# A change to a kernel

A Trainium2 kernel in Tile for eight cores. Each change is traced through the code before it is run; then its result is given, and at the end why.

## The inputs

From the reference program:

~~~python
D_MODEL = 1024
BATCH = 1
SEQ = 512
DEPTH = 2
HEAD_DIM = 64
A_Q_HEADS = 8
A_KV_HEADS = 2
A_GROUP = A_Q_HEADS // A_KV_HEADS
A_WINDOW = 128
A_BLOCK = 128
B_HEADS = 8
GRID_W = 64
NA_KH = 8
NA_KW = 16
RET_HEADS = 8
RET_DK = D_MODEL // RET_HEADS
RET_DV = 2 * D_MODEL // RET_HEADS
RET_CHUNK = 128
D_FF = 4 * D_MODEL
N_EVEN = (DEPTH + 1) // 2
N_ODD = DEPTH // 2
EVEN_SPLITS = (A_Q_HEADS * HEAD_DIM, A_KV_HEADS * HEAD_DIM, A_KV_HEADS * HEAD_DIM,
               B_HEADS * HEAD_DIM, B_HEADS * HEAD_DIM, B_HEADS * HEAD_DIM)
EVEN_IN = sum(EVEN_SPLITS)
EVEN_MIX = (A_Q_HEADS + B_HEADS) * HEAD_DIM
ODD_SPLITS = (RET_HEADS * RET_DK, RET_HEADS * RET_DK, RET_HEADS * RET_DV, RET_HEADS * RET_DV)
ODD_IN = sum(ODD_SPLITS)
ODD_MIX = RET_HEADS * RET_DV
RMS_EPS = 1e-6
GN_EPS = 1e-5
kernel_name = 'hybrid_swa_natten_retention_encoder'
_drawn_inputs = setup_float32
def setup_float32(seed: int = 0) -> dict:
    key = jax.random.key(0)
    ks = jax.random.split(key, 20)
    f32 = jnp.float32
    def nrm(k, shape, scale):
        return jax.random.normal(k, shape, f32) * scale
    def gain(k, shape):
        return 1.0 + 0.02 * jax.random.normal(k, shape, f32)
    hr = jnp.arange(RET_HEADS, dtype=f32)
    gamma = 1.0 - 2.0 ** (-5.0 - hr)
    base_logit = jnp.log(gamma) - jnp.log1p(-gamma)
    return {
        'x': nrm(ks[0], (BATCH, SEQ, D_MODEL), 1.0),
        'attn_norm_e': gain(ks[1], (N_EVEN, D_MODEL)),
        'w_in_e': nrm(ks[2], (N_EVEN, D_MODEL, EVEN_IN), D_MODEL ** -0.5),
        'q_norm_a': gain(ks[3], (N_EVEN, HEAD_DIM)),
        'k_norm_a': gain(ks[4], (N_EVEN, HEAD_DIM)),
        'sink_a': nrm(ks[5], (N_EVEN, A_Q_HEADS), 0.5),
        'q_norm_b': gain(ks[6], (N_EVEN, HEAD_DIM)),
        'k_norm_b': gain(ks[7], (N_EVEN, HEAD_DIM)),
        'rpb_b': nrm(ks[8], (N_EVEN, B_HEADS, 2 * NA_KH - 1, 2 * NA_KW - 1), 0.02),
        'w_out_e': nrm(ks[9], (N_EVEN, EVEN_MIX, D_MODEL), EVEN_MIX ** -0.5),
        'ret_norm_o': gain(ks[10], (N_ODD, D_MODEL)),
        'w_in_o': nrm(ks[11], (N_ODD, D_MODEL, ODD_IN), D_MODEL ** -0.5),
        'decay_fwd_o': base_logit[None] + nrm(ks[12], (N_ODD, RET_HEADS), 0.05),
        'decay_bwd_o': base_logit[None] + nrm(ks[13], (N_ODD, RET_HEADS), 0.05),
        'ret_gn_o': gain(ks[14], (N_ODD, ODD_MIX)),
        'w_out_o': nrm(ks[15], (N_ODD, ODD_MIX, D_MODEL), ODD_MIX ** -0.5),
        'mlp_norm': gain(ks[16], (DEPTH, D_MODEL)),
        'w_mlp_in': nrm(ks[17], (DEPTH, D_MODEL, D_FF), D_MODEL ** -0.5),
        'w_mlp_out': nrm(ks[18], (DEPTH, D_FF, D_MODEL), D_FF ** -0.5),
    }
def setup_float32(seed=0):
    import zlib
    import numpy as np
    out = dict(_drawn_inputs(seed))
    spreads = {}
    factors = {'attn_norm_e': 6.672,
     'q_norm_a': 8.0,
     'k_norm_a': 8.0,
     'sink_a': 8.0,
     'q_norm_b': 8.0,
     'k_norm_b': 8.0,
     'rpb_b': 8.0,
     'ret_norm_o': 3.334,
     'ret_gn_o': 22.415,
     'mlp_norm': 7.427}
    for name, (base, spread) in spreads.items():
        noise = np.random.default_rng([zlib.crc32(name.encode()), seed]).standard_normal(out[name].shape)
        drawn = base * np.exp(spread * noise) if base else spread * noise
        out[name] = __import__('jax').numpy.asarray(drawn.astype(out[name].dtype))
    for name, factor in factors.items():
        out[name] = (out[name] * factor).astype(out[name].dtype)
    return out
def setup_inputs():
    return {k: jnp.asarray(v).astype(jnp.bfloat16) for k, v in setup_float32(0).items()}
~~~

## The kernel

This version passes the check below.

~~~python
import math
import ml_dtypes
import numpy as np
import concourse.bass as bass
from concourse import mybir
BF = mybir.dt.bfloat16
FH = mybir.dt.float16
F32 = mybir.dt.float32
AF = mybir.ActivationFunctionType
OP = mybir.AluOpType
AX = mybir.AxisListType
GROUP = [list(range(8))]
NEG = -1e30
def input_shard_spec():
    c = ("core_a", "core_b", "hbm")
    return {
        "sink_a": (None, c),
        "rpb_b": (None, c, None, None),
        "decay_fwd_o": (None, c),
        "decay_bwd_o": (None, c),
        "ret_gn_o": (None, c),
        "w_mlp_in": (None, None, c),
        "w_mlp_out": (None, c, None),
        "w_out_o": (None, c, None),
    }
def _tables():
    p = np.arange(128)[:, None]
    rel = np.arange(384)[None, :] - 128 - p
    alibi = np.stack([np.where(np.abs(rel) <= 128, -(2.0 ** -(h + 1)) * np.abs(rel), NEG) for h in range(8)])
    cl = (127 - np.arange(128)) % 16
    masks = []
    for t, w0 in enumerate((0, 8, 24, 32)):
        c = 16 * t + cl
        cs = np.clip(c - 8, 0, 48)
        kc = w0 + np.arange(32)
        ok = (kc[None] >= cs[:, None]) & (kc[None] < cs[:, None] + 16)
        masks.append(np.broadcast_to(np.where(ok, 0.0, NEG)[:, None, :], (128, 8, 32)))
    masks = np.stack(masks, 1).reshape(128, 1024)
    return alibi.astype(ml_dtypes.bfloat16), masks.astype(ml_dtypes.bfloat16)
W0 = (0, 8, 24, 32)
WOFF = (16, 8, 8, 0)
def kernel(tc, ins, outs):
    nc = tc.nc
    alibi_np, masks_np = _tables()
    alibi_d = nc.inline_tensor(alibi_np, name="alibi_d")
    masks_d = nc.inline_tensor(masks_np, name="masks_d")
    rp_d = nc.dram_tensor("rp_scratch", [15, 16, 48], BF)
    x = ins["x"][0]
    out = outs[0][0]
    def after(dma, ins):
        info = mybir.DependencyInfo(mybir.DependencyClass.Sync, mybir.DependencyReason.DATA)
        tc.add_manual_dep(dma.ins, ins.ins.name, info, reason="pace the weight loads")
    sb = tc.sbuf_pool(name="sb", bufs=1)
    wk = tc.sbuf_pool(name="wk", bufs=2)
    pmm = tc.psum_pool(name="pmm", bufs=4)
    ptp = tc.psum_pool(name="ptp", bufs=2)
    pac = tc.psum_pool(name="pac", bufs=2)
    with sb as sb, wk as wk, pmm as pmm, ptp as ptp, pac as pac:
        T = lambda shape, dt, name: sb.tile(shape, dt, name=name)
        early_ctx = tc.sbuf_pool(name="early", bufs=1)
        early = early_ctx.__enter__()
        TE = lambda shape, dt, name: early.tile(shape, dt, name=name)
        mm = lambda: pmm.tile([128, 512], F32, name="mm")
        acc512 = lambda: pac.tile([128, 512], F32, name="ac")
        acc_tile = lambda: acc512()[:, 0:256].rearrange("p (k t) -> p k t", t=32)
        V, S, P, G = nc.vector, nc.scalar, nc.tensor, nc.gpsimd
        act = S.activation
        xs = TE([128, 4, 1024], BF, "xs")
        def load_x(n, eng):
            eng.dma_start(out=xs[:, n, :], in_=x[n * 128:(n + 1) * 128, :])
        load_x(0, nc.sync)
        load_x(2, nc.sync)
        load_x(3, nc.sync)
        gsA = T([8, 128], BF, "gsA")
        gsQ = T([2, 128], BF, "gsQ")
        gsB = T([26, 128], BF, "gsB")
        rps = T([15, 64], BF, "rps")
        scal = T([128, 3], BF, "scal")
        fold = lambda nm: ins[nm].rearrange("o (k p) -> (o k) p", p=128)
        V.memset(rps[:], 0.0)
        S.dma_start(out=gsA[:], in_=fold("attn_norm_e"))
        load_x(1, S)
        S.preload_act_table_set("natural_log_exp_and_others")
        sq128 = lambda dt, nm: T([128, 128], dt, nm)
        ident, flip, blk, o1024, o256, identh = (sq128(FH if nm == "identh" else BF, nm)[:] for nm in ("ident", "flip", "blk", "o1024", "o256", "identh"))
        idi = TE([128, 2, 128], F32, "idi")
        G.iota(idi[:, 0], [[1, 128]], base=0, channel_multiplier=-1, allow_small_or_imprecise_dtypes=True)
        G.iota(idi[:, 1], [[1, 128]], base=-127, channel_multiplier=1, allow_small_or_imprecise_dtypes=True)
        pid = nc.sync.partition_id()
        G.dma_start(out=rps[:, 16:47], in_=ins["rpb_b"][0, 0])
        for r0, a, b in ((0, "q_norm_a", "q_norm_b"), (1, "k_norm_a", "k_norm_b")):
            G.dma_start(out=gsQ[r0:r0 + 1, 0:64], in_=ins[a][:, :])
            G.dma_start(out=gsQ[r0:r0 + 1, 64:128], in_=ins[b][:, :])
        kA = TE([128, 512], FH, "kA")
        kB = TE([128, 512], FH, "kB")
        G.memset(kA[64:128, :], 0.0)
        G.memset(kB[0:64, :], 0.0)
        vA = TE([128, 4, 128], BF, "vA")
        vB = TE([128, 8, 128], BF, "vB")
        G.memset(vA[:, :, 64:128], 0.0)
        G.memset(vB[:, :, 0:64], 0.0)
        wrp = TE([128, 8, 48], BF, "wrp")
        base = rp_d[:, :, :]
        win = TE([128, 8, 384], BF, "win")
        w_in = ins["w_in_e"][0].rearrange("(k p) n -> p k n", p=128)
        kv = (pid >> 2) * 64
        def load_win(c):
            for i, off in list(enumerate((pid * 64, 768 + pid * 64, 512 + kv, 1280 + pid * 64, 640 + kv, 1792 + pid * 64)))[2 * c:2 * c + 2]:
                nc.sync.dma_start(out=win[:, :, i * 64:(i + 1) * 64], in_=w_in[:, :, bass.ds(off, 64)])
        load_win(0)
        rwin = bass.AP(rps[:].tensor, rps[:].offset, [rps[:].ap[0], [1, 16], [1, 48]])
        nc.sync.dma_start(out=rp_d[:, :, :], in_=rwin)
        load_win(1)
        load_win(2)
        ali = TE([128, 384], BF, "ali")
        nc.sync.dma_start(out=ali[:], in_=alibi_d[bass.ds(pid, 1), :, :].rearrange("o p n -> (o p) n"))
        nc.sync.dma_start(out=scal[:, 0:1], in_=ins["sink_a"][0:1, 0:1].partition_broadcast(128))
        msk = TE([128, 4, 8, 32], BF, "msk")
        nc.sync.dma_start(out=msk[:], in_=masks_d[:, :].rearrange("p (t r c) -> p t r c", t=4, r=8))
        src = bass.AP(base.tensor, 0, [[48, 128], [768, 8], [1, 48]])
        wrp_dma = nc.sync.dma_start(out=wrp[:], in_=src)
        xo = TE([64, 1024], BF, "xo")
        nc.sync.dma_start(out=xo[:], in_=x[bass.ds(pid * 64, 64), :])
        for i, nm in ((1, "decay_fwd_o"), (2, "decay_bwd_o")):
            nc.sync.dma_start(out=scal[:, i:i + 1], in_=ins[nm][0:1, 0:1].partition_broadcast(128))
        for r0, nr, nm in ((0, 8, "ret_norm_o"), (8, 16, "mlp_norm"), (24, 2, "ret_gn_o")):
            nc.sync.dma_start(out=gsB[r0:r0 + nr, :], in_=fold(nm))
        wo = T([128, 8, 1024], BF, "wo")
        w_oe = ins["w_out_e"][0].rearrange("(g r p) n -> g p r n", g=2, p=64)
        for g in range(2):
            dma = nc.sync.dma_start(out=wo[g * 64:(g + 1) * 64, :, :], in_=w_oe[g])
            after(dma, wrp_dma)
        w1, w2 = [None, None], [None, None]
        def load_mlp(l, w12):
            w1v = w12[:, 0:4, :].rearrange("p a (b n) -> p (a b) n", n=512)
            w2v = w12[:, 4:8, :]
            w1[l] = w1v
            w2[l] = w2v
            s1 = ins["w_mlp_in"][l].rearrange("(k p) n -> p k n", p=128)
            s2 = ins["w_mlp_out"][l].rearrange("(k p) n -> p k n", p=128)
            return [
                *(nc.sync.dma_start(out=w1v[:, 4 * i:4 * i + 4], in_=s1[:, 4 * i:4 * i + 4]) for i in range(2)),
                *(nc.sync.dma_start(out=w2v[:, 2 * i:2 * i + 2], in_=s2[:, 2 * i:2 * i + 2]) for i in range(2)),
            ]
        load_mlp(0, sb.tile([128, 8, 1024], BF, name="w12a", tag="w12a"))
        wio_b = T([128, 8, 768], BF, "wio")
        w_io = ins["w_in_o"][0].rearrange("(k p) n -> p k n", p=128)
        woo = T([128, 2, 1024], BF, "woo")
        def load_wio(c0, n, off):
            return nc.sync.dma_start(out=wio_b[:, :, c0:c0 + n], in_=w_io[:, :, bass.ds(off, n)])
        load0 = [
            load_wio(0, 128, pid * 128),
            load_wio(128, 128, 1024 + pid * 128),
            load_wio(256, 256, 2048 + pid * 256),
            load_wio(512, 256, 4096 + pid * 256),
            nc.sync.dma_start(out=woo[:], in_=ins["w_out_o"][0].rearrange("(c p) n -> p c n", p=128)),
        ]
        part = [T([128, 8, 8, 32], BF, f"part{h}") for h in range(2)]
        prec = [T([128, 8, 8, 32], BF, f"prec{h}") for h in range(2)]
        oa = [T([128, 8, 32], BF, f"oa{h}") for h in range(2)]
        orcm = T([128, 2, 8, 32], BF, "orcm")
        orc = [orcm[:, h] for h in range(2)]
        o2 = [T([128, 2, 256], BF, f"o2{h}") for h in range(2)]
        xg = [[T([128, 8, 32], FH if a == 1 else BF, f"xg{a}{h}") for h in range(2)] for a in range(2)]
        xga = [[T([128, 8, 8, 32], FH if a == 1 else BF, f"xga{a}{h}") for h in range(2)] for a in range(2)]
        fo = T([64, 1024], BF, "fo")
        class Ctx:
            pass
        C = Ctx()
        def open_cc(shared):
            C.ctx = tc.collective(replica_groups=GROUP, shared_outs=shared, sems=20)
            C.cc = C.ctx.__enter__()
            C.sems = list(C.cc.sems)
        def close_cc():
            C.ctx.__exit__(None, None, None)
        open_cc([s[:] for s in (*prec, orcm, *xga[0], *xga[1])])
        def a2a(dst, src, pat):
            s = C.sems.pop(0)
            inc = C.cc.remote_dma_broadcast_einops(dst, src, remote_sem=s, rearrange=pat)
            C.cc.wait_inc(s, inc, acquire=[dst])
        def gather(dst, src, pat):
            s = C.sems.pop(0)
            inc = C.cc.remote_dma_broadcast_einops(dst, src, remote_sem=s, repeat=pat)
            C.cc.wait_inc(s, inc, acquire=[dst])
        order_ctx = tc.manual_schedule(engines={mybir.EngineType.PE, mybir.EngineType.DVE, mybir.EngineType.Activation, mybir.EngineType.Pool})
        order_ctx.__enter__()
        eps6 = T([128, 1], F32, "eps6")
        V.memset(eps6[:], 1e-6)
        V.tensor_scalar(ident, idi[:, 0], 0.0, None, op0=OP.is_equal)
        V.tensor_scalar(identh, idi[:, 0], 0.0, None, op0=OP.is_equal)
        V.tensor_scalar(flip, idi[:, 1], 0.0, None, op0=OP.is_equal)
        V.memset(o1024, 1.0 / 1024)
        V.memset(o256, 1.0 / 256)
        one = T([128, 128], BF, "one")[:]
        V.memset(one, 1.0)
        V.memset(blk, 0.0)
        for i in (0, 64):
            V.memset(blk[i:i + 64, i:i + 64], 1.0 / 64)
        eps5 = T([128, 1], F32, "eps5")
        V.memset(eps5[:], 1e-5)
        c80 = T([128, 1], F32, "c80")
        V.memset(c80[:], 80.0)
        lnk = T([128, 1], F32, "lnk")
        V.memset(lnk[:], -0.5 * math.log(128.0))
        gcA = T([128, 8], F32, "gcA")
        gcQ = T([128, 2], F32, "gcQ")
        gq = T([128, 1], F32, "gq")[:]
        gcol = T([128, 26], F32, "gcol")
        def gains(stage, n, dst, mul=1.0):
            gps = ptp.tile([128, 64], BF, name="tp")
            P.transpose(gps[:, 0:n], stage[:], ident[0:n, 0:n])
            V.tensor_scalar(dst[:], gps[:, 0:n], mul, None, op0=OP.mult)
        xT = TE([128, 8, 512], FH, "xT")
        ss = T([128, 4], F32, "ss")
        rs = T([128, 4], F32, "rs")
        E = T([128, 4], F32, "E")
        dE = TE([128, 4, 128], BF, "dE")
        gA = gcA[:].unsqueeze(2).to_broadcast([128, 8, 128])
        def x_sq(n):
            junk = wk.tile([128, 1024], BF, name="junk", bufs=1)
            act(junk[:], xs[:, n, :], AF.Square, accum_out=ss[:, n:n + 1])
        def x_eps(hh):
            ns = slice(2 * hh, 2 * hh + 2)
            G.tensor_scalar(E[:, ns], ss[:, ns], 1e-6 / 1024 / 256, 1e-12 / 256, op0=OP.mult, op1=OP.add)
            for n in (2 * hh, 2 * hh + 1):
                V.tensor_scalar(dE[:, n, :], ident, E[:, n:n + 1], None, op0=OP.mult)
        def msk_add(ts):
            for t in ts:
                G.tensor_tensor(msk[:, t], wrp[:, :, WOFF[t]:WOFF[t] + 32], msk[:, t], OP.add)
        def e_bcast(ps, n, stop):
            P.matmul(ps, one, dE[:, n, :], start=True, stop=stop, skip_group_check=True)
        qT = TE([128, 512], FH, "qT")
        vT = TE([128, 512], BF, "vT")
        hs = lambda hh: slice(256 * hh, 256 * hh + 256)
        pq = [[mm()[:, 0:256] for _ in range(2)] for _ in range(2)]
        sqs, rqs = {}, {}
        def MM(b, hh):
            for k in range(8):
                P.matmul(pq[b][hh], win[:, k, b * 128:(b + 1) * 128], xT[:, k, hs(hh)], start=k == 0, stop=k == 7, skip_group_check=True)
        def SQ(b, hh):
            sqs[b, hh] = wk.tile([128, 256], BF, name="qsq")
            act(sqs[b, hh][:], pq[b][hh], AF.Square)
        def SS(hh):
            ms = ptp.tile([128, 2, 256], F32, name="tp")
            for b in range(2):
                for c in range(2):
                    e_bcast(ms[:, b, 128 * c:128 * c + 128], 2 * hh + c, False)
                P.matmul(ms[:, b], blk, sqs[b, hh][:], start=False, stop=True, skip_group_check=True)
            rqs[hh] = (wk.tile([128, 2, 256], F32, name="rq"), ms)
        def LE(hh):
            rq, ms = rqs[hh]
            act(rq[:], ms[:], AF.Ln)
            act(rq[:], rq[:], AF.Exp, scale=-0.5)
        def FQ(hh):
            V.scalar_tensor_tensor(qT[:, hs(hh)], pq[0][hh], gq, rqs[hh][0][:, 0, :], OP.mult, OP.mult)
        def FA(hh):
            V.tensor_tensor(kA[0:64, hs(hh)], pq[1][hh][0:64], rqs[hh][0][0:64, 1, :], OP.mult)
        def FB(hh):
            V.tensor_tensor(kB[64:128, hs(hh)], pq[1][hh][64:128], rqs[hh][0][64:128, 1, :], OP.mult)
        vps = acc512()
        def warm(n, ps=None):
            ps = mm()[:, 0:128] if ps is None else ps[:, 0:128]
            for _ in range(n):
                P.matmul(ps, ident, ident, start=True, stop=True)
        sk, lam, l1 = (T([128, 2], F32, nm) for nm in ("sk", "lam", "l1"))
        nlb = T([128, 1], F32, "nlb")
        def decay1():
            V.tensor_copy(sk[:], scal[:, 1:3])
            V.scalar_tensor_tensor(l1[:], sk[:], -1.0, sk[:], OP.mult, OP.max)
            V.tensor_scalar(lam[:], sk[:], 0.0, None, op0=OP.min)
            act(l1[:], l1[:], AF.Exp, scale=-1.0)
            act(l1[:], l1[:], AF.Ln, bias=1.0)
        def decay2():
            V.tensor_tensor(lam[:], lam[:], l1[:], OP.subtract)
            V.tensor_scalar(nlb[:], lam[:, 1:2], -1.0, None, op0=OP.mult)
        def MV(hh, k0, k1):
            for k in range(k0, k1):
                P.matmul(vps[:, hs(hh)], win[:, k, 256:384], xT[:, k, hs(hh)], start=k == 0, stop=k == 7, skip_group_check=True)
        tps = {}
        def x_t(n):
            tp = tps[n] = ptp.tile([128, 8, 128], BF, name="tp")
            for k in range(8):
                P.transpose(tp[:, k, :], xs[:, n, k * 128:(k + 1) * 128], ident)
        def x_evac(n):
            xc = xT[:, :, n * 128:(n + 1) * 128]
            V.tensor_tensor(xc, tps[n][:], gA, OP.mult)
        rsb = TE([128, 512], F32, "rsb")
        def RSB():
            ps = acc512()
            for n in range(4):
                e_bcast(ps[:, 128 * n:128 * n + 128], n, True)
            def fin():
                act(rsb[:], ps[:], AF.Ln, scale=1e6)
                act(rsb[:], rsb[:], AF.Exp, scale=-0.5)
            return fin
        wps = acc512()
        warm(8, wps)
        x_t(0)
        gains(gsA, 8, gcA, 1.0 / 16)
        for n in range(4):
            x_sq(n)
        warm(5, wps)
        x_evac(0)
        x_t(1)
        warm(2, wps)
        x_evac(1)
        x_t(2)
        x_evac(2)
        x_t(3)
        x_evac(3)
        MM(0, 0)
        gains(gsQ, 2, gcQ)
        x_eps(0)
        V.tensor_scalar(gq, gcQ[:, 0:1], gcQ[:, 1:2], 0.125, op0=OP.mult, op1=OP.mult)
        x_eps(1)
        SQ(0, 0)
        MM(1, 0)
        SQ(1, 0)
        SS(0)
        LE(0)
        MM(0, 1)
        SQ(0, 1)
        FQ(0)
        FA(0)
        msk_add((0, 1))
        MM(1, 1)
        SQ(1, 1)
        SS(1)
        qB = TE([128, 4, 8, 16], FH, "qB")
        kBr = kB[:].rearrange("p (r c) -> p r c", c=64)
        acc = [acc_tile() for _ in range(2)]
        started = [False, False]
        tiles = []
        for n in range(4):
            lo, hi = max(0, n - 1), min(4, n + 2)
            N = (hi - lo) * 128
            c0 = (lo - (n - 1)) * 128
            tiles.append(dict(A=True, n=n, lo=lo, N=N, q=qT[:, n * 128:(n + 1) * 128], k=kA[:, lo * 128:hi * 128], bias=[(ident, ali[:, c0:c0 + N])]))
        for t in range(4):
            bias = [(flip, msk[:, t].rearrange("p r c -> p (r c)"))]
            tiles.append(dict(A=False, t=t, N=256, q=qB[:, t].rearrange("p r c -> p (r c)"), k=kBr[:, :, W0[t]:W0[t] + 32], bias=bias))
        def scores(d):
            N = d["N"]
            n1 = N + 1 if d["A"] else N
            sc = d["sc"] = mm()[:, 0:n1]
            P.matmul(sc[:, 0:N], d["q"], d["k"], start=True, stop=False, skip_group_check=True)
            for perm, b in d["bias"]:
                P.matmul(sc[:, 0:N], perm, b, start=False, stop=False, skip_group_check=True)
            if d["A"]:
                P.matmul(sc[:, N:n1], ident, scal[:, 0:1], start=False, stop=True, skip_group_check=True)
        def soft(d):
            n1 = d["sc"].shape[-1]
            negm = wk.tile([128, 1], F32, name="negm")
            V.tensor_reduce(negm[:], d["sc"], AX.X, OP.max, negate=True)
            d["p"] = wk.tile([128, 400], FH, name="p", bufs=3)
            d["sm"] = wk.tile([128, 1], F32, name="sm")
            act(d["p"][:, 0:n1], d["sc"], AF.Exp, bias=negm[:], accum_out=d["sm"][:])
        def norm_t(d):
            ri = wk.tile([128, 1], F32, name="ri")
            V.reciprocal(ri[:], d["sm"][:])
            dg = wk.tile([128, 128], FH, name="dg")
            V.tensor_scalar(dg[:], identh, ri[:], None, op0=OP.mult)
            J = d["N"] // 128
            tp = d["tp"] = ptp.tile([128, 3, 128], F32, name="tp")
            for _ in range(d.get("warm", 0)):
                P.matmul(tp[:, 0, :], identh, identh, start=True, stop=True)
            for j in range(J):
                P.matmul(tp[:, j, :], d["p"][:, j * 128:(j + 1) * 128], dg[:], start=True, stop=True)
        def evac(d):
            J = d["N"] // 128
            tp = d["tp"]
            d["pT"] = wk.tile([128, 3, 128], FH, name="pT", bufs=5)
            act(d["pT"][:, 0:J, :], tp[:, 0:J, :], AF.Copy)
        def pv1(h, lhsT, rhs, outap):
            P.matmul(outap, lhsT, rhs, start=not started[h], stop=False, skip_group_check=True)
            started[h] = True
        def pv(d):
            pT = d["pT"]
            if d["A"]:
                n = d["n"]
                for j in range(d["N"] // 128):
                    for h in range(2):
                        pv1(h, vA[:, d["lo"] + j, :], pT[:, j, :].rearrange("p (r c) -> p r c", c=64)[:, :, h * 32:(h + 1) * 32], acc[h][:, 2 * n:2 * n + 2, :])
            else:
                t = d["t"]
                h = t // 2
                for j in range(2):
                    pv1(h, vB[:, t * 2 + j, :], pT[:, j, :], acc[h][:, :, 16 * (t % 2):16 * (t % 2) + 16])
                if t % 2 == 1:
                    V.tensor_copy(oa[h][:], acc[h][:])
                    a2a(orc[h], oa[h][:], "R p S f -> S p R f")
        vW = TE([128, 4, 8, 32], BF, "vW")
        di = T([128, 25, 32], F32, "di")
        xr0 = T([128, 8, 64], BF, "xr0")
        vt = {}
        def v_evac():
            V.tensor_tensor(vT[:], vps[:], rsb[:], OP.mult)
            vTr = vT[:].rearrange("p (r c) -> p r c", c=64)
            for t in range(4):
                G.tensor_copy(vW[:, t], vTr[:, :, W0[t]:W0[t] + 32])
            for a in range(4):
                G.iota(di[a * 32:(a + 1) * 32], [[32, 25], [1, 32]], base=-(64 * a + 288), channel_multiplier=-1, allow_small_or_imprecise_dtypes=True)
        def vA_t():
            tp = pmm.tile([128, 8, 128], BF, name="vtp", tag="mm")
            for n in range(4):
                P.transpose(tp[:, n, :], vT[:, n * 128:(n + 1) * 128], ident)
            V.tensor_copy(vA[:, :, 0:64], tp[:, 0:4, 0:64])
        def vB_t():
            tp = vt[1] = pmm.tile([128, 8, 128], BF, name="vtp", tag="mm")
            for t in range(4):
                for hf in range(2):
                    P.transpose(tp[:, t * 2 + hf, :], vW[:, t, 4 * hf:4 * hf + 4, :].rearrange("p r c -> p (r c)"), ident)
        def vB_evac():
            V.tensor_copy(vB[:, :, 64:128], vt[1][:, :, 64:128])
        def residual():
            gains(gsB, 26, gcol)
            xrp = ptp.tile([128, 8, 64], BF, name="tp")
            for k in range(8):
                P.transpose(xrp[:, k, :], xo[:, k * 128:(k + 1) * 128], ident[0:64, 0:64])
            act(xr0[:], xrp[:], AF.Copy)
        s_, f_, n_, e_, p_ = (lambda i, g=g: g(tiles[i]) for g in (scores, soft, norm_t, evac, pv))
        for i in range(3, 6):
            tiles[i]["warm"] = 4
        s_(0)
        MV(0, 0, 4)
        rsb_fin = RSB()
        MV(0, 4, 8)
        LE(1)
        f_(0)
        FQ(1)
        G.tensor_copy(qB[:], qT[:].rearrange("p (r t c) -> p t r c", t=4, c=16))
        msk_add((2, 3))
        FA(1)
        rsb_fin()
        s_(1)
        f_(1)
        s_(2)
        MV(1, 0, 4)
        n_(0)
        f_(2)
        FB(0)
        s_(3)
        MV(1, 4, 8)
        e_(0)
        n_(1)
        FB(1)
        f_(3)
        v_evac()
        s_(4)
        e_(1)
        n_(2)
        f_(4)
        s_(5)
        e_(2)
        n_(3)
        f_(5)
        vA_t()
        s_(6)
        e_(3)
        n_(4)
        f_(6)
        p_(0)
        s_(7)
        vB_t()
        p_(1)
        e_(4)
        n_(5)
        f_(7)
        p_(2)
        e_(5)
        n_(6)
        vB_evac()
        p_(3)
        n_(7)
        p_(4)
        e_(6)
        p_(5)
        e_(7)
        p_(6)
        p_(7)
        decay1()
        residual()
        dmat = T([128, 25, 32], BF, "dmat")
        fl = lambda t: t[:].rearrange("p w c -> p (w c)")
        decay2()
        warm(14)
        early_ctx.__exit__(None, None, None)
        late_ctx = tc.sbuf_pool(name="late", bufs=1, reuse_waits="tile")
        late = late_ctx.__enter__()
        w12l = late.tile([128, 8, 1024], BF, name="w12l")
        load1 = load_mlp(1, w12l)
        prec2 = [late.tile([128, 8, 8, 32], BF, name=f"prec2{h}") for h in range(2)]
        xga2 = [late.tile([128, 8, 8, 32], BF, name=f"xga2{h}") for h in range(2)]
        def gb(c0, n=8):
            return gcol[:, c0:c0 + n].unsqueeze(2).to_broadcast([128, n, 32])
        def sqmm(sq):
            ms = ptp.tile([128, 32], F32, name="tp")
            for k in range(8):
                P.matmul(ms[:], o1024, sq[:, k, :], start=k == 0, stop=k == 7)
            ln = wk.tile([128, 32], F32, name="ln")
            act(ln[:], ms[:], AF.Ln, bias=eps6[:])
            return ln
        def rb(r, n=8):
            return r[:].unsqueeze(1).to_broadcast([128, n, 32])
        def r2_of(sq, nm, inv=False):
            ln = sqmm(sq)
            r2 = T([128, 32], F32, nm)
            act(r2[:], ln[:], AF.Exp, scale=-1.0)
            if inv:
                d = T([128, 32], F32, nm + "d")
                act(d[:], ln[:], AF.Exp)
                return r2, d
            return r2
        def square(src):
            sq = wk.tile([128, 8, 32], BF, name="osq")
            act(sq[:], src, AF.Square)
            return sq
        marks = {}
        def relu2(ps, hb, f, on_act):
            r = wk.tile([128, 256], F32, name="relu", bufs=4)
            act(r[:], ps, AF.Relu)
            if on_act:
                act(hb[:, f, :], r[:], AF.Square)
            else:
                V.tensor_tensor(hb[:, f, :], r[:], r[:], OP.mult)
        def mlp_in(l, h, X, f, hb, on_act=True):
            ps = mm()[:, 0:256]
            for k in range(8):
                marks[l, h, f] = P.matmul(ps, w1[l][:, k, f * 128:(f + 1) * 128], X[:, :, k, :], start=k == 0, stop=k == 7)
            relu2(ps, hb, f, on_act)
        def put(h, m, ps, on_act=None):
            dst = part[h][:, :, m, :]
            src = ps.rearrange("p (s t) -> p s t", t=32)
            if m % 2 if on_act is None else on_act:
                act(dst, src, AF.Copy)
            else:
                V.tensor_copy(dst, src)
        def mlp_out(l, h, hb, m):
            def part_f(ps, m, f):
                marks[l, h, 4 + m] = P.matmul(ps, w2[l][:, f, m * 128:(m + 1) * 128], hb[:, f, :], start=f == 0, stop=f == 3, skip_group_check=True)
            if m == 0:
                pair = [mm()[:, 0:256] for _ in range(2)]
                for i in range(2):
                    for f in range(3):
                        part_f(pair[i], i, f)
                for i in range(2):
                    part_f(pair[i], i, 3)
                    put(h, i, pair[i])
            elif m > 1:
                ps = mm()[:, 0:256]
                for f in range(4):
                    part_f(ps, m, f)
                put(h, m, ps)
        A2 = "R p S m t -> S p R m t"
        def send(h, m0, m1, pr):
            a2a(pr[h][:, :, m0:m1, :], part[h][:, :, m0:m1, :], A2)
        def part_sum(pr, m0, m1, ps, first=True):
            for r in range(8):
                P.matmul(ps[:, m0:m1, :].rearrange("p k t -> p (k t)"), ident, pr[:, r, m0:m1, :].rearrange("p k t -> p (k t)"), start=first and r == 0, stop=r == 7, skip_group_check=True)
        def part_red(pr, m0, m1, dst):
            V.tensor_reduce(dst, pr[:, :, m0:m1, :].rearrange("p r k t -> p k t r"), AX.X, OP.add)
        x1, r2a, x1sq = [None, None], [None, None], [None, None]
        for h in range(2):
            x1[h] = T([128, 8, 32], F32, f"x1_{h}")
            x1sq[h] = wk.tile([128, 8, 32], BF, name="osq")
        psj = []
        for j in range(2):
            ps = acc512()[:, 0:256].rearrange("p (k t) -> p k t", t=64)
            psj.append(ps)
            js = slice(4 * j, 4 * j + 4)
            P.matmul(ps, ident, xr0[:, js], start=True, stop=False, skip_group_check=True)
            for m in range(4):
                for r in range(8):
                    P.matmul(ps[:, m, :], wo[:, r, (4 * j + m) * 128:(4 * j + m + 1) * 128], orcm[:, :, r, :], start=False, stop=r == 7, skip_group_check=True)
            V.tensor_tensor(xg[0][0][:, js], ps[:, :, 0:32], gb(8 + 4 * j, 4), OP.mult)
            gather(xga[0][0][:, :, js], xg[0][0][:, js], "R p k t -> S p R k t")
            V.tensor_tensor(xg[0][1][:, js], ps[:, :, 32:64], gb(8 + 4 * j, 4), OP.mult)
        gather(xga[0][1][:], xg[0][1][:], "R p k t -> S p R k t")
        warm(20)
        for h in range(2):
            for j in range(2):
                js = slice(4 * j, 4 * j + 4)
                src = psj[j][:, :, 32 * h:32 * h + 32]
                act(x1sq[h][:, js], src, AF.Square)
                act(x1[h][:, js], src, AF.Copy)
        x2 = [None, None]
        x2sq = [None, None]
        x2s = [None, None]
        def odd_x2(h, j, on_pe):
            if j == 0:
                x2[h] = T([128, 8, 32], F32, f"x2_{h}")
                x2sq[h] = wk.tile([128, 8, 32], BF, name="osq")
                x2t[h] = wk.tile([128, 8, 32], F32, name="t1")
            js = slice(4 * j, 4 * j + 4)
            src = t1 = x2t[h][:, js]
            if on_pe:
                ps = acc_tile()
                part_sum(prec[h], 4 * j, 4 * j + 4, ps)
                src = ps[:, js]
            else:
                part_red(prec[h], 4 * j, 4 * j + 4, t1)
            V.tensor_tensor(t1, src, rb(r2a[h], 4), OP.mult)
            V.tensor_tensor(x2[h][:, js], t1, x1[h][:, js], OP.add)
        def x2_sq(h, j):
            js = slice(4 * j, 4 * j + 4)
            act(x2sq[h][:, js], x2[h][:, js], AF.Square)
        x2t = {}
        def odd_send(h):
            ln = sqmm(x2sq[h])
            r1 = wk.tile([128, 32], F32, name="r1")
            act(r1[:], ln[:], AF.Exp, scale=-0.5)
            t2 = wk.tile([128, 8, 32], F32, name="t2")
            V.tensor_tensor(t2[:], x2[h][:], gb(0), OP.mult)
            if h == 0:
                V.tensor_tensor(xg[1][h][:], t2[:], rb(r1), OP.mult)
                gather(xga[1][h][:], xg[1][h][:], "R p k t -> S p R k t")
            else:
                for j in range(2):
                    js = slice(4 * j, 4 * j + 4)
                    V.tensor_tensor(xg[1][h][:, js], t2[:, js], rb(r1, 4), OP.mult)
                    gather(xga[1][h][:, :, js], xg[1][h][:, js], "R p k t -> S p R k t")
            xhi, xlo = (T([128, 8, 32], BF, f"x{nm}{h}") for nm in ("hi", "lo"))
            G.tensor_copy(xhi[:], x2[h][:])
            G.tensor_tensor(xlo[:], x2[h][:], xhi[:], OP.subtract)
            x2s[h] = (xhi, xlo)
        qo = T([128, 2, 256], BF, "qo")
        ko = T([128, 4, 128], BF, "ko")
        vo = T([128, 4, 256], BF, "vo")
        sg = T([128, 2, 2, 256], BF, "sg")
        Xc = [None, None]
        def odd_copy(h):
            Xc[h] = wk.tile([128, 8, 8, 32], FH, name="Xc", bufs=1)
            for j in range(2):
                rs_ = slice(4 * j, 4 * j + 4)
                V.tensor_copy(Xc[h][:, :, rs_], xga[1][h][:, rs_].rearrange("p r k t -> p k r t"))
        def odd_qk(h, bs=(0, 1)):
            X = xga[1][h]
            for b in bs:
                ps = mm()[:, 0:256]
                for k in range(8):
                    P.matmul(ps, wio_b[:, k, b * 128:(b + 1) * 128], X[:, :, k, :], start=k == 0, stop=k == 7)
                dst = qo[:, h, :] if b == 0 else ko[:, 2 * h:2 * h + 2, :].rearrange("p a t -> p (a t)")
                if (h, b) == (1, 1):
                    V.tensor_copy(dst, ps)
                else:
                    act(dst, ps, AF.Copy)
        def odd_v(h, js=(0, 1)):
            for j in js:
                ps = mm()[:, 0:256]
                for k in range(8):
                    P.matmul(ps, Xc[h][:, k, 4 * j:4 * j + 4, :].rearrange("p r t -> p (r t)"), wio_b[:, k, 256:512], start=k == 0, stop=k == 7)
                vj = wk.tile([128, 256], BF, name="vj")
                nm = wk.tile([128, 1], F32, name="nm")
                act(vj[:], ps, AF.Copy, scale=-1.0 / 256, accum_out=nm[:])
                V.tensor_scalar(vo[:, 2 * h + j, :], ps, nm[:], None, op0=OP.add)
        gps, sig = {}, {}
        def odd_g(h, bs):
            X = xga[1][h]
            gps[h] = acc512()[:].rearrange("p (b t) -> p b t", b=2)
            for b in bs:
                for k in range(8):
                    P.matmul(gps[h][:, b, :], wio_b[:, k, 512 + b * 128:640 + b * 128], X[:, :, k, :], start=k == 0, stop=k == 7, skip_group_check=True)
        def silu(h, steps=range(4)):
            if h not in sig:
                sig[h] = wk.tile([128, 2, 256], F32, name="sige")
            e = sig[h][:]
            for s in steps:
                if s == 0:
                    act(e, gps[h], AF.Relu, bias=c80[:])
                elif s == 1:
                    act(e, e, AF.Exp, scale=-1.0, bias=c80[:])
                elif s == 2:
                    act(e, e, AF.Ln, bias=1.0)
                else:
                    act(e, e, AF.Exp, scale=-1.0)
        def silu_gate(h, bs=(0, 1)):
            e = sig[h]
            for b in bs:
                V.scalar_tensor_tensor(sg[:, b, h, :], gps[h][:, b, :], gcol[:, 24 + b:25 + b], e[:, b, :], OP.mult, OP.mult)
        hbs = {}
        def hb_tile(l, h):
            hbs[l, h] = wk.tile([128, 4, 256], BF, name="hb")
            return hbs[l, h]
        hb = hb_tile(0, 0)
        pss = [mm()[:, 0:256] for _ in range(4)]
        for j in range(2):
            for f in range(4):
                for k in range(4 * j, 4 * j + 4):
                    marks[0, 0, f] = P.matmul(pss[f], w1[0][:, k, f * 128:(f + 1) * 128], xga[0][0][:, :, k, :], start=k == 0, stop=k == 7, skip_group_check=True)
                if j == 1:
                    relu2(pss[f], hb, f, f % 2 == 1)
            if j == 0:
                e1 = xga2[0][:].rearrange("p r k t -> p (r k t)").bitcast(F32)[:, 0:800]
                V.tensor_scalar(e1, fl(di), nlb[:], None, op0=OP.mult)
        r2a[0] = r2_of(x1sq[0], "r2_00")
        r2a[1] = r2_of(x1sq[1], "r2_01")
        for m in range(8):
            mlp_out(0, 0, hb, m)
            if m == 0:
                V.scalar_tensor_tensor(fl(di), fl(di), lam[:, 0:1], e1, OP.mult, OP.min)
            if m == 3:
                act(fl(dmat), fl(di), AF.Exp, bias=lnk[:])
            if m % 4 == 3:
                send(0, m - 3, m + 1, prec)
        hb = hb_tile(0, 1)
        for f in range(4):
            mlp_in(0, 1, xga[0][1], f, hb)
            if f == 0:
                odd_x2(0, 0, False)
            if f == 1:
                x2_sq(0, 0)
                odd_x2(0, 1, True)
            if f == 2:
                x2_sq(0, 1)
        for m in range(8):
            mlp_out(0, 1, hb, m)
            if m == 1:
                odd_send(0)
            if m % 4 == 3:
                send(1, m - 3, m + 1, prec)
        aTs = [wk.tile([128, 4, 256], BF, name="aT") for _ in range(2)]
        def ret_scores(h, kts):
            aT = aTs[h]
            for kt in kts:
                ps = mm()[:, 0:256]
                P.matmul(ps, ko[:, kt, :], qo[:, h, :], start=True, stop=True)
                w0 = h - kt // 2 - 8 * (kt % 2) + 9
                V.tensor_tensor(aT[:, kt, :].rearrange("p (r c) -> p r c", c=32), ps.rearrange("p (r c) -> p r c", c=32), dmat[:, w0:w0 + 15:2, :], OP.mult)
        odd_qk(0)
        odd_copy(0)
        for j in range(2):
            odd_x2(1, j, True)
            x2_sq(1, j)
        odd_v(0, (0,))
        odd_send(1)
        odd_v(0, (1,))
        odd_g(0, (0, 1))
        ret_scores(0, (0, 1))
        silu(0)
        odd_copy(1)
        odd_qk(1, (1,))
        odd_v(1, (0,))
        ret_scores(0, (2, 3))
        silu_gate(0)
        odd_v(1, (1,))
        odd_qk(1, (0,))
        fr = sb.tile([64, 8, 1024], BF, name="fr", tag="w12a")
        close_cc()
        open_cc([*(s[:] for s in (*prec2, *prec, *xga2)), fr[:]])
        ysg, ysq, yps = {}, {}, {}
        def ret_pv(h):
            ps = mm()[:].rearrange("p (b t) -> p b t", b=2)
            for b in range(2):
                for kt in range(4):
                    P.matmul(ps[:, b, :], vo[:, kt, b * 128:(b + 1) * 128], aTs[h][:, kt, :], start=kt == 0, stop=kt == 3, skip_group_check=True)
            ysq[h] = wk.tile([128, 2, 256], BF, name="ysq")
            act(ysq[h][:], ps, AF.Square)
            yps[h] = ps
            if h == 0:
                ret_gate(h)
        def ret_gate(h):
            ysg[h] = wk.tile([128, 2, 256], BF, name="ysg")
            V.tensor_tensor(ysg[h][:], yps[h], sg[:, :, h, :], OP.mult)
        def ret_norm(h, then=None):
            ms = ptp.tile([128, 256], F32, name="tp")
            for b in range(2):
                P.matmul(ms[:], o256, ysq[h][:, b, :], start=b == 0, stop=b == 1)
            rt = wk.tile([128, 256], F32, name="rt")
            act(rt[:], ms[:], AF.Ln, bias=eps5[:])
            act(rt[:], rt[:], AF.Exp, scale=-0.5)
            if then:
                then()
            for b in range(2):
                V.tensor_tensor(o2[h][:, b, :], ysg[h][:, b, :], rt[:], OP.mult)
        XP = (((0, 4), (4, 6), (6, 8)), ((0, 4), (4, 8)))
        def odd_out(h, also=None):
            for m in range(8):
                ps = mm()[:, 0:256]
                for b in range(2):
                    P.matmul(ps, woo[:, b, m * 128:(m + 1) * 128], o2[h][:, b, :], start=b == 0, stop=b == 1)
                put(h, m, ps, m % 2 == 1 if h else m in (3, 7))
                if also:
                    also(m)
                for m0, m1 in XP[h]:
                    if m == m1 - 1:
                        send(h, m0, m1, prec2)
        x3, r2b, x3sq = [None, None], [None, None], [None, None]
        x3ps = {}
        def odd_x3(h, j):
            m0, m1 = XP[h][j]
            js = slice(m0, m1)
            ps = acc_tile() if j == 0 or h else (ptp.tile([128, 512], F32, name="tp") if j == 1 else mm())[:, 0:256].rearrange("p (k t) -> p k t", t=32)
            x3ps.setdefault(h, {})[j] = ps
            for i, part2 in enumerate(x2s[h]):
                P.matmul(ps[:, js].rearrange("p k t -> p (k t)"), ident, part2[:, js].rearrange("p k t -> p (k t)"), start=i == 0, stop=False, skip_group_check=True)
            part_sum(prec2[h], m0, m1, ps, False)
            V.tensor_tensor(xg[0][h][:, js], ps[:, js], gb(16 + m0, m1 - m0), OP.mult)
            gather(xga2[h][:, :, js], xg[0][h][:, js], "R p k t -> S p R k t")
        def odd_x3v(h):
            x3[h] = T([128, 8, 32], F32, f"x3_{h}")
            t1 = wk.tile([128, 8, 32], F32, name="t1")
            part_red(prec2[h], 0, 4, t1[:, 0:4])
            V.tensor_tensor(x3[h][:, 0:4], t1[:, 0:4], x2[h][:, 0:4], OP.add)
            V.tensor_tensor(xg[0][h][:, 0:4], x3[h][:, 0:4], gb(16, 4), OP.mult)
            gather(xga2[h][:, :, 0:4], xg[0][h][:, 0:4], "R p k t -> S p R k t")
        def x3_save(h):
            pss = x3ps[h]
            if x3[h] is None:
                x3[h] = T([128, 8, 32], F32, f"x3_{h}")
            x3sq[h] = wk.tile([128, 8, 32], BF, name="osq")
            for j, (m0, m1) in enumerate(XP[h]):
                js = slice(m0, m1)
                if j in pss:
                    V.tensor_copy(x3[h][:, js], pss[j][:, js])
                act(x3sq[h][:, js], pss[j][:, js] if j in pss else x3[h][:, js], AF.Square)
        def also(m):
            if m % 2 == 0:
                silu(1, (m // 2,))
        ret_pv(0)
        ret_scores(1, (0, 1))
        ret_norm(0)
        odd_g(1, (0, 1))
        ret_scores(1, (2, 3))
        odd_out(0, also)
        silu_gate(1)
        ret_pv(1)
        for j in range(3):
            odd_x3(0, j)
        ret_gate(1)
        ret_norm(1)
        warm(10)
        x3_save(0)
        odd_out(1)
        xd = [T([128, 8, 32], BF, f"xd{i}") for i in range(2)]
        xdf = late.tile([128, 8, 32], F32, name="xdf")
        def x3d(d):
            G.tensor_tensor(xdf[:], x3[1][:], rb(d), OP.mult)
            G.tensor_copy(xd[0][:], xdf[:])
            G.tensor_tensor(xd[1][:], xdf[:], xd[0][:], OP.subtract)
        def finish_v(m0, m1, on_pe):
            n = m1 - m0
            t1 = wk.tile([128, 4, 32], F32, name="t1f")
            src = t1[:]
            if on_pe:
                ps = acc_tile()
                part_sum(prec[0], m0, m1, ps)
                src = ps[:, m0:m1]
            else:
                part_red(prec[0], m0, m1, t1[:])
            V.tensor_tensor(t1[:], src, rb(r2b[0], n), OP.mult)
            xb = wk.tile([128, 4, 32], BF, name="xb")
            V.tensor_tensor(xb[:], t1[:], x3[0][:, m0:m1], OP.add)
            return xb
        def finish_p(m0, m1):
            n = m1 - m0
            ps = acc_tile() if m0 < 6 else mm()[:, 0:256].rearrange("p (k t) -> p k t", t=32)
            for i in range(2):
                P.matmul(ps[:, m0:m1, :].rearrange("p k t -> p (k t)"), ident, xd[i][:, m0:m1].rearrange("p k t -> p (k t)"), start=i == 0, stop=False, skip_group_check=True)
            part_sum(prec[1], m0, m1, ps, False)
            xb = wk.tile([128, 4, 32], BF, name="xb")
            V.tensor_tensor(xb[:, 0:n], ps[:, m0:m1], rb(r2b[1], n), OP.mult)
            return xb
        def finish_t(h, m0, m1, xb):
            ho = slice(32 * h, 32 * h + 32)
            n = m1 - m0
            cs = slice(128 * m0, 128 * m1)
            tp = ptp.tile([32, 4, 128], BF, name="tp")
            for k in range(n):
                P.transpose(tp[:, k, :], xb[:, k, :], ident)
            V.tensor_copy(fo[ho, cs], tp[:, 0:n].rearrange("p k f -> p (k f)"))
            gather(fr[ho, :, cs], fo[ho, cs], "R p f -> S p R f")
            nc.sync.dma_start(out=out.rearrange("(r h p) d -> h p r d", h=2, p=32)[h][:, :, cs], in_=fr[ho, :, cs])
        hb = hb_tile(1, 0)
        for f in range(4):
            mlp_in(1, 0, xga2[0], f, hb)
            if f == 0:
                odd_x3v(1)
            if f == 3:
                odd_x3(1, 1)
                x3_save(1)
        r2b[0] = r2_of(x3sq[0], "r2_10")
        for m in range(8):
            mlp_out(1, 0, hb, m)
            if m == 5:
                r2b[1], d1 = r2_of(x3sq[1], "r2_11", True)
            if m == 7:
                send(0, 4, 8, prec)
                x3d(d1)
            if m == 3:
                send(0, 0, 4, prec)
        hb = hb_tile(1, 1)
        for f in range(4):
            mlp_in(1, 1, xga2[1], f, hb)
            if f == 0:
                xb0 = finish_v(0, 4, True)
            if f == 1:
                finish_t(0, 0, 4, xb0)
                xb1 = finish_v(4, 8, True)
            if f == 3:
                finish_t(0, 4, 8, xb1)
        for m in range(8):
            mlp_out(1, 1, hb, m)
            if m in (3, 5, 7):
                send(1, {3: 0, 5: 4, 7: 6}[m], m + 1, prec)
        finish_t(1, 0, 4, finish_p(0, 4))
        xb1 = finish_p(4, 6)
        xb2 = finish_p(6, 8)
        finish_t(1, 4, 6, xb1)
        finish_t(1, 6, 8, xb2)
        close_cc()
        order_ctx.__exit__(None, None, None)
        late_ctx.__exit__(None, None, None)
        for dma, at in zip((*load0, *load1), ((0, 0, 0), (0, 0, 0), (0, 0, 1), (0, 0, 2), (0, 0, 11), (0, 1, 0), (0, 1, 1), (0, 1, 11), (0, 1, 11))):
            after(dma, marks[at])
~~~

## The check

Each version is built for the chip and then run in the instruction-level simulator with its race detector on. The run must end, and the outputs must be finite and agree with the reference within bounds. A version can fail by a data race, a semaphore race, a deadlock, NaN or inf, wrong values, a read of memory that it has not written, or a refusal by the build. The simulator fills memory that was never written with NaN and refuses most reads of bytes that still belong to an earlier tile. Tile gives a tile its slot at its first write; tiles of one tag take their slots in the order in which the code first writes them, while other ready work may be reordered; a deadlock over slots is found when the kernel is built. The race detector takes semaphore waits and drains, with what follows from them, as order. Queue order serves between TensorE's matmuls and transposes, except in the row-tile case below; on another engine it does not order a compute instruction's write after an earlier compute instruction's read, whatever the distance. It also counts as data races, when nothing orders them, two engines on one PSUM bank and 32-partition quadrant, reads included; two matmuls from different row tiles of one tiling mode into one bank and quadrant; and two Pool instructions in which different Q7 cores both read or both write the same 16 partitions, the cores being counted from each operand's start partition. A wait on an engine's compute instruction covers its earlier compute instructions. Most reads of SBUF or PSUM bytes last written under another tensor's name are refused, padding included.

## Change 1, to the kernel above

~~~diff
--- before.py
+++ after.py
@@ -656,17 +656,18 @@
         gps, sig = {}, {}
         def odd_g(h, bs):
             X = xga[1][h]
-            gps[h] = acc512()[:].rearrange("p (b t) -> p b t", b=2)
+            if h not in gps:
+                gps[h] = acc512()[:].rearrange("p (b t) -> p b t", b=2)
             for b in bs:
                 for k in range(8):
                     P.matmul(gps[h][:, b, :], wio_b[:, k, 512 + b * 128:640 + b * 128], X[:, :, k, :], start=k == 0, stop=k == 7, skip_group_check=True)
-        def silu(h, steps=range(4)):
+        def silu(h, steps=range(4), bs=slice(0, 2)):
             if h not in sig:
                 sig[h] = wk.tile([128, 2, 256], F32, name="sige")
-            e = sig[h][:]
+            e = sig[h][:, bs]
             for s in steps:
                 if s == 0:
-                    act(e, gps[h], AF.Relu, bias=c80[:])
+                    act(e, gps[h][:, bs], AF.Relu, bias=c80[:])
                 elif s == 1:
                     act(e, e, AF.Exp, scale=-1.0, bias=c80[:])
                 elif s == 2:
@@ -707,42 +708,43 @@
             mlp_in(0, 1, xga[0][1], f, hb)
             if f == 0:
                 odd_x2(0, 0, False)
-            if f == 1:
+                odd_x2(0, 1, False)
+            if f == 2:
                 x2_sq(0, 0)
-                odd_x2(0, 1, True)
-            if f == 2:
                 x2_sq(0, 1)
         for m in range(8):
             mlp_out(0, 1, hb, m)
-            if m == 1:
+            if m == 0:
                 odd_send(0)
             if m % 4 == 3:
                 send(1, m - 3, m + 1, prec)
         aTs = [wk.tile([128, 4, 256], BF, name="aT") for _ in range(2)]
         def ret_scores(h, kts):
-            aT = aTs[h]
-            for kt in kts:
-                ps = mm()[:, 0:256]
-                P.matmul(ps, ko[:, kt, :], qo[:, h, :], start=True, stop=True)
+            ps = mm()[:].rearrange("p (a t) -> p a t", a=2)
+            for a, kt in enumerate(kts):
+                P.matmul(ps[:, a], ko[:, kt, :], qo[:, h, :], start=True, stop=True, skip_group_check=True)
+            return lambda: ret_decay(h, kts, ps)
+        def ret_decay(h, kts, ps):
+            for a, kt in enumerate(kts):
                 w0 = h - kt // 2 - 8 * (kt % 2) + 9
-                V.tensor_tensor(aT[:, kt, :].rearrange("p (r c) -> p r c", c=32), ps.rearrange("p (r c) -> p r c", c=32), dmat[:, w0:w0 + 15:2, :], OP.mult)
+                V.tensor_tensor(aTs[h][:, kt, :].rearrange("p (r c) -> p r c", c=32), ps[:, a].rearrange("p (r c) -> p r c", c=32), dmat[:, w0:w0 + 15:2, :], OP.mult)
         odd_qk(0)
         odd_copy(0)
         for j in range(2):
-            odd_x2(1, j, True)
+            odd_x2(1, j, j == 1)
             x2_sq(1, j)
         odd_v(0, (0,))
         odd_send(1)
         odd_v(0, (1,))
         odd_g(0, (0, 1))
-        ret_scores(0, (0, 1))
+        ret_scores(0, (0, 1))()
         silu(0)
         odd_copy(1)
         odd_qk(1, (1,))
         odd_v(1, (0,))
-        ret_scores(0, (2, 3))
+        ret_scores(0, (2, 3))()
+        odd_v(1, (1,))
         silu_gate(0)
-        odd_v(1, (1,))
         odd_qk(1, (0,))
         fr = sb.tile([64, 8, 1024], BF, name="fr", tag="w12a")
         close_cc()
@@ -772,13 +774,13 @@
                 then()
             for b in range(2):
                 V.tensor_tensor(o2[h][:, b, :], ysg[h][:, b, :], rt[:], OP.mult)
-        XP = (((0, 4), (4, 6), (6, 8)), ((0, 4), (4, 8)))
+        XP = (((0, 4), (4, 8)), ((0, 4), (4, 8)))
         def odd_out(h, also=None):
             for m in range(8):
                 ps = mm()[:, 0:256]
                 for b in range(2):
                     P.matmul(ps, woo[:, b, m * 128:(m + 1) * 128], o2[h][:, b, :], start=b == 0, stop=b == 1)
-                put(h, m, ps, m % 2 == 1 if h else m in (3, 7))
+                put(h, m, ps, m % 2 == 1 if h else m in (1, 3, 7))
                 if also:
                     also(m)
                 for m0, m1 in XP[h]:
@@ -796,15 +798,17 @@
             part_sum(prec2[h], m0, m1, ps, False)
             V.tensor_tensor(xg[0][h][:, js], ps[:, js], gb(16 + m0, m1 - m0), OP.mult)
             gather(xga2[h][:, :, js], xg[0][h][:, js], "R p k t -> S p R k t")
-        def odd_x3v(h):
-            x3[h] = T([128, 8, 32], F32, f"x3_{h}")
-            t1 = wk.tile([128, 8, 32], F32, name="t1")
-            part_red(prec2[h], 0, 4, t1[:, 0:4])
-            V.tensor_tensor(x3[h][:, 0:4], t1[:, 0:4], x2[h][:, 0:4], OP.add)
-            V.tensor_tensor(xg[0][h][:, 0:4], x3[h][:, 0:4], gb(16, 4), OP.mult)
-            gather(xga2[h][:, :, 0:4], xg[0][h][:, 0:4], "R p k t -> S p R k t")
+        def odd_x3v(h, j):
+            if j == 0:
+                x3[h] = T([128, 8, 32], F32, f"x3_{h}")
+            js = slice(4 * j, 4 * j + 4)
+            t1 = wk.tile([128, 4, 32], F32, name="t1f")
+            part_red(prec2[h], 4 * j, 4 * j + 4, t1[:])
+            V.tensor_tensor(x3[h][:, js], t1[:], x2[h][:, js], OP.add)
+            V.tensor_tensor(xg[0][h][:, js], x3[h][:, js], gb(16 + 4 * j, 4), OP.mult)
+            gather(xga2[h][:, :, js], xg[0][h][:, js], "R p k t -> S p R k t")
         def x3_save(h):
-            pss = x3ps[h]
+            pss = x3ps.get(h, {})
             if x3[h] is None:
                 x3[h] = T([128, 8, 32], F32, f"x3_{h}")
             x3sq[h] = wk.tile([128, 8, 32], BF, name="osq")
@@ -815,20 +819,22 @@
                 act(x3sq[h][:, js], pss[j][:, js] if j in pss else x3[h][:, js], AF.Square)
         def also(m):
             if m % 2 == 0:
-                silu(1, (m // 2,))
+                silu(1, (m // 2,), slice(1, 2))
         ret_pv(0)
-        ret_scores(1, (0, 1))
+        dec = ret_scores(1, (0, 1))
+        dec2 = ret_scores(1, (2, 3))
+        dec()
         ret_norm(0)
-        odd_g(1, (0, 1))
-        ret_scores(1, (2, 3))
+        dec2()
+        odd_g(1, (0,))
+        silu(1, range(4), slice(0, 1))
+        odd_g(1, (1,))
         odd_out(0, also)
         silu_gate(1)
         ret_pv(1)
-        for j in range(3):
-            odd_x3(0, j)
+        odd_x3(0, 0)
         ret_gate(1)
-        ret_norm(1)
-        warm(10)
+        ret_norm(1, lambda: odd_x3(0, 1))
         x3_save(0)
         odd_out(1)
         xd = [T([128, 8, 32], BF, f"xd{i}") for i in range(2)]
@@ -874,9 +880,9 @@
         for f in range(4):
             mlp_in(1, 0, xga2[0], f, hb)
             if f == 0:
-                odd_x3v(1)
+                odd_x3v(1, 0)
+                odd_x3v(1, 1)
             if f == 3:
-                odd_x3(1, 1)
                 x3_save(1)
         r2b[0] = r2_of(x3sq[0], "r2_10")
         for m in range(8):
@@ -892,10 +898,10 @@
         for f in range(4):
             mlp_in(1, 1, xga2[1], f, hb)
             if f == 0:
-                xb0 = finish_v(0, 4, True)
+                xb0 = finish_v(0, 4, False)
             if f == 1:
                 finish_t(0, 0, 4, xb0)
-                xb1 = finish_v(4, 8, True)
+                xb1 = finish_v(4, 8, False)
             if f == 3:
                 finish_t(0, 4, 8, xb1)
         for m in range(8):
~~~

### Trace

1. The diff, hunk by hunk.
 - `odd_g`: reuses `gps[h]` if present. `silu`: gains a `bs` slice of `sig[h]` and `gps[h]`.
 - `mlp_in(0, 1)` loop: `odd_x2(0, 1)` goes from PE to VectorE, at f == 0; both `x2_sq` at f == 2; `odd_send(0)` at m == 0.
 - `ret_scores`: two score products in one `mm` bank, with the VectorE multiply in a returned closure.
 - `odd_x2(1, 0)` goes to VectorE; `odd_v(1, (1,))` precedes `silu_gate(0)`.
 - `XP[0]`: two pieces instead of three; `put` engine choice gains m = 1.
 - `odd_x3v(h, j)`: both halves, tag `t1f`; `x3_save` uses `x3ps.get`.
 - Middle section: scores for h = 1 issued together, `odd_g(1)` split around a `silu`, `odd_x3(0, 1)` inside `ret_norm(1)`, `warm(10)` removed.
 - `odd_x3(1, 1)` becomes `odd_x3v(1, 1)`; `finish_v` reduces on VectorE.

2. Split `odd_g(1)`. The first call takes one `ac` tile, a bank of 2 x 256 fp32, and writes columns 0-255. `silu(1, range(4), slice(0, 1))` has ACT read `gps[1][:, 0:1]`, shape [128, 1, 256], into `sig[1][:, 0:1]` of the same shape. The second call finds `h in gps` and writes columns 256-511 of the same bank. Could PE write while ACT reads? Both accesses are to one tile, and Tile serializes any same-bank pair of two engines within a tensor, so PE waits for the Relu. Does `start=True` of b = 1 damage b = 0? The Trainium skill on PSUM says that `first_mm` clears bits of the bank and not data; b = 0 ended at k = 7 and nothing adds to it later. Data for b = 0 survives for `silu_gate(1)`.

3. Silu steps. For b = 0, steps 0..3 run at once. For b = 1, `also` runs at m = 0, 2, 4, 6 with steps 0, 1, 2, 3 on `slice(1, 2)`. Each b gets Relu, Exp, Ln, Exp once. `silu_gate(1)` follows `odd_out(0, also)` and reads both halves of `sig[1]`, all written. h = 0 uses the default `slice(0, 2)`, hence the old shape.

4. `ret_scores` bank. `ps` is [128, 2, 256] F32, 2048 bytes, one bank. For kts (0, 1): a = 0 writes columns 0-255, a = 1 writes 256-511, each a single complete K = 128 matmul. The second start clears bits only. `ret_decay` reads `ps[:, 0]` and `ps[:, 1]`, each [128, 256], viewed as [128, 8, 32]. `w0` for h = 1: kt 0 → 10, kt 1 → 2, kt 2 → 9, kt 3 → 1; the largest index is 10 + 14 = 24 in 25 rows. For h = 0 the first is 9. The closure binds the call's local `ps`, so `dec` and `dec2` keep separate banks. All four kt are written into `aTs[1]` before `ret_pv(1)`. The h = 0 calls end in `()`, so their multiply is issued too.

5. Slots of `mm` (4). `ret_pv(0)` holds one until the Square and `ret_gate(0)`; `dec` one, `dec2` one. PE order is pv(0), scores, scores, `ms`, g(1,0), g(1,1), `odd_out`. VectorE order is gate(0), dec, norm multiplies, dec2. The fourth product of `odd_out(0)` needs a slot freed by gate(0), which precedes everything that waits on `odd_out`. No cycle forms.

6. Slots of `ac` (2). Sequence after `psj[0]`, `psj[1]`: x2(1, 1), gps[0], gps[1], x3(0, 0), then `finish_p`. x2(1, 1) is released by `V.tensor_tensor(t1, src, ...)`; gps[0] by `silu_gate(0)`, still ahead of gps[1]'s consumers. `silu_gate(0)` moved behind `odd_v(1, (1,))`, whose matmuls use `mm` and `Xc[1]`, neither waiting on the gate. gps[1]'s slot needs only the x2(1, 1) reads. x3(0, 0) takes gps[0]'s.

7. Slots of `tp` (2). `ret_norm(1)` writes `ms`; ACT's Ln frees it; `then()` calls `odd_x3(0, 1)`, which takes the [128, 512] F32 tile, one bank, held until `x3_save(0)`. The next `tp` is `sqmm(x3sq[0])`, after the save. Would `then()` block the core in a cross-core cycle? Its input is `prec2[0][:, :, 4:8]`, sent by every core at m = 7 of `odd_out(0)`, which is issued earlier on every core and depends on nothing that `then()` delays.

8. `odd_x2(0, *)`. j = 0 makes `x2[0]`, `x2sq[0]`, `x2t[0]`; j = 1 reduces `prec[0][:, :, 4:8]` into `t1` = `x2t[0][:, 4:8]`, multiplies by `r2a[0]` (set before the loop), adds `x1[0][:, 4:8]`. `x2_sq` at f == 2 fills both halves before `sqmm` in `odd_send(0)`. At m == 0 `mlp_out` has issued m = 0 and 1 together, so the new call point is clean. `x2sq[0]` takes the `osq` slot of `x1sq[0]`, whose reads precede. h = 1: j = 0 on VectorE, j = 1 on PE with its own tile; both write `x2[1]`.

9. Cross-core reuse of `prec`. Some of the readers changed from PE to VectorE. Peers overwrite `prec[0]` only in the second collective, which lists `prec` in its shared outs after all `odd_x2`. Those reads also feed `x2`, then `xg[1]` gathers and everything that a peer needs before its second-round send, so the read precedes by data as well.

10. `XP` and x3. `odd_out(0)` sends (0, 4) at m = 3 and (4, 8) at m = 7. `odd_x3(0, 0)` and `(0, 1)` sum those, and `x3ps[0]` has keys 0 and 1; `x3_save(0)` loops two pieces. `xga2[0]` is filled 0:4 and 4:8. No index 2 remains in use.

11. `odd_x3v(1, j)`. j = 0 creates `x3[1]`; t1 is [128, 4, 32] F32, matching `finish_v`'s `t1f`. The halves write `x3[1]`, `xg[0][1]` and gather to `xga2[1]` at 0:4 and 4:8. `x3_save(1)` gets `{}`, so no copy, and squares `x3[1]`, written for both halves. The hi/lo pair of h = 1 is written and no matmul reads it, which is harmless.

12. Semaphores. First context: 2 (orc) + 3 (xg) + 4 (sends) + 3 (`odd_send`) = 12. Second: 2 + 2 (`odd_out`) + 2 + 2 (x3 gathers) + 2 + 2 (half 0 sends, finishes) + 3 + 3 = 18, within 20. Each pops its own.

13. `finish_v(…, False)`: `part_red(prec[0], m0, m1, t1[:])` gives F32 [128, 4, 32]; then an in-place multiply and an add to `x3[0]`. One arrives by `send(0, 0, 4)`, the other by `send(0, 4, 8)`; both are issued before the h = 1 loop. The operands are all SBUF. `marks` keys (0, 0, 11), (0, 1, 11) and the rest still exist.

14. Removing `warm(10)` removes only PE filler and one `mm` tile; no reader existed. Space does not grow: `t1f` and the other tags existed already.

15. Weighing: no fault was found. The riskiest new access is PE's write of `gps[1][:, 1]` beside ACT's read of `gps[1][:, 0]` in one bank; sharing one tile through `if h not in gps` lets Tile order it, and the completed b = 0 group closes the bit question. The forecast is that the version passes.

Verdict before the run: it passes the check (chance of passing: 88 in 100).

### Result

The version passed the check.

## Why change 1 passed

A near version read memory that it had not written, or went out of bounds:

~~~text
concourse.bass_interp.WorkerFailure: Worker process crashed during simulation: 1 (exit code 1), 2 (exit code 1), 3 (exit code 1), 4 (exit code 1), 5 (exit code 1), 6 (exit code 1), 7 (exit code 1), 8 (exit code 1)
Worker 1 raised RuntimeError: Attempt to read data for psum tensor ac_1292 (id: 87) accessed memory that's potentially conflicting with
- ac_1161 (line 64, id: 75)
(The other workers' errors are in this exception's `raised`, and on stderr.)
~~~

From that version to this one:

~~~diff
--- before.py
+++ after.py
@@ -657,5 +657,6 @@
         def odd_g(h, bs):
             X = xga[1][h]
-            gps[h] = acc512()[:].rearrange("p (b t) -> p b t", b=2)
+            if h not in gps:
+                gps[h] = acc512()[:].rearrange("p (b t) -> p b t", b=2)
             for b in bs:
                 for k in range(8):
~~~

The split of `odd_g(1, ...)` is the easiest place to break. The first call writes `gps[1][:, 0]` and the second writes `gps[1][:, 1]`. Later `silu_gate(1)` reads both halves through one handle, `gps[h][:, b, :]`. `if h not in gps:` keeps both in one `ac` tile. The second group's start clears bits of the bank and not data (the Trainium skill's page on PSUM), so the finished half 0 keeps its values. Tile orders PE's second write against ACT's Relu read, because both touch one tile.

The near version lacks only that guard. Its second call takes a new `ac` tile and rebinds `gps[1]`, with only half 1 written. `silu(1, (m // 2,), slice(1, 2))` still reads a written half. `silu_gate(1)` with b = 0 then reads half 0, whose bytes were last written under an older tile's name. The message says that: a read for `ac_1292` conflicts with `ac_1161`. The pair is not named by role. Likely `ac_1292` is the second `gps[1]` and `ac_1161` is `gps[0]`, since `ac` has two slots and the first `gps[1]` holds the other. The deciding rule is the check's refusal of bytes last written under another tensor's name.

The trace in hindsight. Step 2 decided it, together with step 3's note that `silu_gate(1)` reads both halves. Step 15 names the guard but ties it to bank ordering; the near run shows its other work, keeping half 0 under the name that is read.

Step 5 is false in "The fourth product of `odd_out(0)` needs a slot freed by gate(0)". With four `mm` slots, pv(0) and the two score tiles hold three and m = 0 takes the fourth. The second product, m = 1, needs pv(0)'s slot; the fourth needs `dec2`'s. No cycle follows either way, since those VectorE operations are issued earlier.

The pass settles the doubts on slots, on `prec` reuse and on the 12 and 18 semaphores for the simulator; a chip run is not run.

To carry over. When a PSUM tile's filling is split over several calls of a helper that allocates it, check that every call uses the same tile, and that the later reader of all parts finds each part written under the handle it holds.
